# A change to a kernel

A Trainium2 kernel in raw Bass. Each change is traced through the code before it is run; then its result is given, and at the end why.

## The inputs

From the reference program:

~~~python
D_MODEL = 1024
BATCH = 1
SEQ = 512
DEPTH = 2
N_MIXERS = 2
N_CONV_LAYERS = (DEPTH + N_MIXERS - 1) // N_MIXERS
N_ATTN_LAYERS = DEPTH // N_MIXERS
NORM_EPS = 1e-6
CONV_WIDTH = 3
HEAD_DIM = 64
HEADS_PER_GROUP = D_MODEL // HEAD_DIM
DILATED_GROUPS = ((128, 1), (512, 4), (2048, 16))
N_ATTN_GROUPS = len(DILATED_GROUPS)
QKV_WIDTH = N_ATTN_GROUPS * 3 * HEADS_PER_GROUP * HEAD_DIM
ROPE_THETA = 10000.0
N_EXPERT_GROUPS = 4
EXPERTS_PER_GROUP = 4
N_EXPERTS = N_EXPERT_GROUPS * EXPERTS_PER_GROUP
FINE_TOP_K = 2
EXPERT_FF = D_MODEL // 2
kernel_name = "hybrid_shortconv_dilated_attn_hmoe"
_drawn_inputs = setup_inputs
def setup_inputs(seed: int = 0) -> dict:
    key = jax.random.key(seed)
    ks = jax.random.split(key, 20)
    f32 = jnp.float32
    nrm = lambda k, shape, s: jax.random.normal(k, shape, f32) * s
    d_s = D_MODEL ** -0.5
    return {
        "x": nrm(ks[0], (BATCH, SEQ, D_MODEL), 1.0),
        "positions": jnp.broadcast_to(jnp.arange(SEQ, dtype=jnp.int32), (BATCH, SEQ)),
        "norm_mix": 1.0 + nrm(ks[1], (DEPTH, D_MODEL), 0.05),
        "norm_ffn": 1.0 + nrm(ks[2], (DEPTH, D_MODEL), 0.05),
        "norm_final": 1.0 + nrm(ks[3], (D_MODEL,), 0.05),
        "conv_w_in": nrm(ks[4], (N_CONV_LAYERS, D_MODEL, 3 * D_MODEL), d_s),
        "conv_w": nrm(ks[5], (N_CONV_LAYERS, CONV_WIDTH, D_MODEL), CONV_WIDTH ** -0.5),
        "conv_w_out": nrm(ks[6], (N_CONV_LAYERS, D_MODEL, D_MODEL), d_s),
        "attn_w_qkv": nrm(ks[7], (N_ATTN_LAYERS, D_MODEL, QKV_WIDTH), d_s),
        "attn_w_o": nrm(ks[8], (N_ATTN_LAYERS, D_MODEL, D_MODEL), d_s),
        "w_coarse": nrm(ks[9], (DEPTH, D_MODEL, N_EXPERT_GROUPS), d_s),
        "b_coarse": nrm(ks[10], (DEPTH, N_EXPERT_GROUPS), 0.01),
        "w_fine": nrm(ks[11], (DEPTH, N_EXPERT_GROUPS, D_MODEL, EXPERTS_PER_GROUP), d_s),
        "b_fine": nrm(ks[12], (DEPTH, N_EXPERT_GROUPS, EXPERTS_PER_GROUP), 0.01),
        "w_gate": nrm(ks[13], (DEPTH, N_EXPERTS, D_MODEL, EXPERT_FF), d_s),
        "w_up": nrm(ks[14], (DEPTH, N_EXPERTS, D_MODEL, EXPERT_FF), d_s),
        "w_down": nrm(ks[15], (DEPTH, N_EXPERTS, EXPERT_FF, D_MODEL), EXPERT_FF ** -0.5),
    }
def setup_inputs(seed=0):
    import zlib
    import numpy as np
    out = dict(_drawn_inputs(seed))
    spreads = {}
    factors = {'b_coarse': 6.709, 'b_fine': 3.953}
    for name, (base, spread) in spreads.items():
        noise = np.random.default_rng([zlib.crc32(name.encode()), seed]).standard_normal(out[name].shape)
        drawn = base * np.exp(spread * noise) if base else spread * noise
        out[name] = __import__('jax').numpy.asarray(drawn.astype(out[name].dtype))
    for name, factor in factors.items():
        out[name] = (out[name] * factor).astype(out[name].dtype)
    return out
~~~

## The kernel

This version passes the check below. Parts that the changes do not touch are left out, as marked.

~~~python
from contextlib import ExitStack
import numpy as np
import concourse.bass as bass
from concourse import mybir
ALU = mybir.AluOpType
ACT = mybir.ActivationFunctionType
AX = mybir.AxisListType
F = mybir.dt.float32
FR = mybir.dt.float32r
BF = mybir.dt.bfloat16
I32 = mybir.dt.int32
P = 128
D = 1024
S = 512
NT = S // P
KD = D // P
FF = 512
KF = FF // P
NG, NPG = 4, 4
NE = NG * NPG
# ... lines 21 to 25 left out
CAND = NE * NT
MAX_ITEMS = NE + 2 * S // P
MIN_ITEMS = NE
# ... lines 29 to 31 left out
RAW, SPLIT = 3, 2
MRAW, MSPLIT = 6, 3
FIRST_X, LAST_A = 3, 3
U_OUT, U_QKV, U_O, U_END = 12, 16, 52, 56
def build(nc, x, positions, norm_mix, norm_ffn, norm_final, conv_w_in, conv_w, conv_w_out, attn_w_qkv,
# ... lines 37 to 50 left out
    gate_v = w_gate.rearrange("l e (p k) n -> l e p k n", k=KD)
    up_v = w_up.rearrange("l e (p k) n -> l e p k n", k=KD)
    down_v = w_down.rearrange("l e (k p) n -> l e p k n", p=P)
    with ExitStack() as ctx:
# ... lines 55 to 156 left out
        exp512 = keep("exp512", [P, NE])
# ... lines 158 to 198 left out
        e12 = temp("e12", [P, 2, NT, NE])
        apart = temp("apart", [P, NT, NE])
        used = temp("used", [P, NT, NE], FR)
        slot_base = temp("slot_base", [P, NT, NE])
        row_count = temp("row_count", [P, NE])
        row_counts = temp("row_counts", [P, NE, NT], FR)
# ... lines 205 to 233 left out
        split_hi, split_lo, unit_done = sem("split_hi"), sem("split_lo"), sem("unit_done")
# ... lines 235 to 239 left out
        x_turned, x_hi, x_lo = sem("x_turned"), sem("x_hi"), sem("x_lo")
        block_done, u_ready = sem("block_done"), sem("u_ready")
        gated, mix_hi, mix_lo = sem("gated"), sem("mix_hi"), sem("mix_lo")
        c_ready = sem("c_ready")
        proj_done = sem("proj_done")
        h_saved, h_back, qkv_done = sem("h_saved"), sem("h_back"), sem("qkv_done")
        hn_stored = [sem(f"hn_stored{i}") for i in range(2)]
        out_stored = [sem(f"out_stored{i}") for i in range(2)]
        rope_in, qkT_ready, v_ready = sem("rope_in"), sem("qkT_ready"), sem("v_ready")
        trig_turned, trig_moved = sem("trig_turned"), sem("trig_moved")
        scored, masked, expd, p_turned, pt_ready, pv_done, o_stored = (
            sem("scored"), sem("masked"), sem("expd"), sem("p_turned"), sem("pt_ready"),
            sem("pv_done"), sem("o_stored"))
        gap_step, scales_ready, spread, merged = sem("gap_step"), sem("scales_ready"), sem("spread"), sem("merged")
        scales_turned, scales_copied = sem("scales_turned"), sem("scales_copied")
        stat_copied = sem("stat_copied")
        logits_copied, logits_turned = sem("logits_copied"), sem("logits_turned")
        row_scaled, row_gained = sem("row_scaled"), sem("row_gained")
        hi_piece = sem("hi_piece")
        first_half_in = sem("first_half_in")
        mix_gain_in, ident_ready, rstd_turned = sem("mix_gain_in"), sem("ident_ready"), sem("rstd_turned")
        wr_ready, logits_done, ex_in, ex_out, used_ready = (
            sem("wr_ready"), sem("logits_done"), sem("ex_in"), sem("ex_out"), sem("used_ready"))
        pos_done, onehots, list_step, valid_ready, rank_done, item_oh_ready, items_done = (
            sem("pos_done"), sem("onehots"), sem("list_step"), sem("valid_ready"),
            sem("rank_done"), sem("item_oh_ready"), sem("items_done"))
        routed, prefix_done, first_ready = sem("routed"), sem("prefix_done"), sem("first_ready")
        zero_ready, zeroed, x_zeroed = sem("zero_ready"), sem("zeroed"), sem("x_zeroed")
        M = []
        for l in range(2):
            M.append({k: sem(f"m{l}_{k}") for k in (
                "hi", "lo", "done", "rows_in", "turned", "xhi", "xlo", "silu", "act", "aturned", "ahi",
                "alo", "y", "ystored", "col", "dest", "gate_ready", "gate_listed", "last_cols",
                "last_ready", "last_hi", "last_lo", "placed")})
            M[l]["raw_in"] = [sem(f"m{l}_raw_in{i}") for i in range(MRAW)]
            M[l]["pick_in"] = [sem(f"m{l}_pick_in{i}") for i in range(NT)]
        block = ctx.enter_context(nc.Block())
        def product(pe, o, a_hi, a_lo, b_hi, b_lo, first, last):
            pe.matmul(o, a_hi, b_hi, start=first, stop=False)
            pe.matmul(o, a_hi, b_lo, start=False, stop=False)
            return pe.matmul(o, a_lo, b_hi, start=False, stop=last)
        def wait_in_block(eng, c, q, b):
            if b < 3:
                eng.wait_ge(block_done, c * 9 + 3 * q + b + 1)
            else:
                eng.wait_ge(unit_done, c * 6 + SPLIT + 2 * q + 2)
        def spread_bank(hb, s):
            return 4 if s == 0 and hb % 2 else 6
        def parts_of(rev):
            return (2, 0, 1) if rev == 0 else (0, 1, 2)
        def wait_qkv(eng, rev, n, r):
            if r < 3:
                eng.wait_ge(qkv_done, rev * 9 + 3 * n + r + 1)
            else:
                eng.wait_ge(unit_done, rev * 6 + SPLIT + U_QKV + 2 * n + 2)
        def norm_weight(uc, rev, k):
            unit, n = rev * 6 + uc, 4 * (uc % 2) + k
            layer = 0 if unit < U_OUT else 1
            return mix_gain[:, layer, n:n + 1]
        def normed(uc, rev):
            return rev * 6 + uc < U_OUT or U_QKV <= rev * 6 + uc < U_O
        def out_blocks(j):
            return near_o[j // 2][:, 2 * (j % 2):2 * (j % 2) + 2, :].rearrange("p a n -> p (a n)")
        def later_items(eng):
            return eng.value_load(items[0:1, ITEM_COLS:ITEM_COLS + 1], min_val=MIN_ITEMS - 1, max_val=MAX_ITEMS - 1)
        def before_last_item(eng):
            return eng.value_load(items[0:1, ITEM_COLS + 1:ITEM_COLS + 2], min_val=MIN_ITEMS - 2, max_val=MAX_ITEMS - 2)
        def third_last_item(eng):
            return eng.value_load(items[0:1, ITEM_COLS + 2:ITEM_COLS + 3], min_val=MIN_ITEMS - 3, max_val=MAX_ITEMS - 3)
        @block.sync
        def _(sp):
            def dense(uc, rev, src):
                sp.wait_ge(split_lo, rev * 6 + uc + 1)
                sp.sem_inc(sp_passed, 1)
                sp.dma_start(raw[uc % RAW][:, :, :], src).then_inc(raw_in[uc % RAW], 16)
            def unit(l, c, rev, src, view):
                s = M[l]
                sp.wait_ge(s["lo"], rev * 6 + c + 1)
                sp.sem_inc(sp_passed, 1)
                dst = m_raw[c % MRAW][:, :, :]
# ... lines 320 to 346 stand in the diff
                sp.wait_ge(M[l]["ystored"], before_last_item(sp) * 16)
                sp.sem_inc(sp_passed, 1)
                for r in range(NT):
                    sp.wait_ge(M[l]["lo"], later * 6 + (MRAW + 1 + r))
                    sp.sem_inc(sp_passed, 1)
                    for c in range(2):
                        sp.dma_start(y_pick[2 * r + c][:, :], y_dram[l][c * S + r * P:c * S + (r + 1) * P, :]
                                     ).then_inc(M[l]["pick_in"][r], 16)
            def qkv_unit(j, chunk, first):
                part = (2, 0, 1)[j // 2] if first else j // 2
                col = (chunk % NATT) * (3 * D) + (chunk // NATT) * 512 + part * D
                dense(U_QKV + j, chunk, w_qkv_v[:, 4 * (j % 2):4 * (j % 2) + 4, bass.ds(col, 512)])
            def norm_gain(k):
                sp.dma_start(gain[:, :], gains[k].to_broadcast([P, D])).then_inc(gain_in, 16)
            def router_weights(l):
                sp.dma_start(wc_raw[:, :, :], w_coarse[l].rearrange("(p k) g -> p k g", k=KD)).then_inc(router_in, 16)
                for g in range(NG):
                    sp.dma_start(wf_raw[:, g, :, :], w_fine[l, g].rearrange("(p k) e -> p k e", k=KD)
                                 ).then_inc(router_in, 16)
                sp.dma_start(bias_r[:, 0:NG], b_coarse[l:l + 1, :].to_broadcast([P, NG])).then_inc(router_in, 16)
                sp.dma_start(bias_r[:, NG:NG + NE], b_fine[l].rearrange("(o g) e -> o (g e)", o=1)
                             .to_broadcast([P, NE])).then_inc(router_in, 16)
                sp.dma_start(gain_p[:, :], norm_ffn[l].rearrange("(p k) -> p k", k=KD)).then_inc(router_in, 16)
            def conv_unit(uc, c):
                q, kh = uc // 2, uc % 2
                col = c * 512 + (D, 2 * D, 0)[q]
                dense(uc, c, w_in_v[:, 4 * kh:4 * kh + 4, col:col + 512])
            for r in range(NT):
                sp.dma_start(h[:, r, :], x_v[:, r, :]).then_inc(x_in[r], 16)
            sp.dma_start(raw[0][:, 0:2, :], w_in_v[:, 0:2, D:D + 512]).then_inc(first_half_in, 16)
            sp.dma_start(raw[0][:, 2:4, :], w_in_v[:, 2:4, D:D + 512]).then_inc(raw_in[0], 16)
            for c in range(2):
                for uc in range(1 - c, 6):
                    conv_unit(uc, c)
            router_weights(0)
            norm_gain(0)
            for j in range(4):
                dense(U_OUT + j, 0, w_out_v[:, 4 * (j % 2):4 * (j % 2) + 4, 512 * (j // 2):512 * (j // 2) + 512])
                if j < 2:
                    sp.wait_ge(zero_ready, 1)
                    sp.dma_start(y_dram[j].rearrange("(a p) d -> p a d", p=P),
                                 zero_rows[:, :].unsqueeze(1).to_broadcast([P, 2 * S // P, D])).then_inc(zeroed, 16)
            def store_rows(l):
                for r in range(NT):
                    if r < 2:
                        sp.wait_ge(hn_ready, 2 * l + r + 1)
                    else:
                        sp.wait_ge(row_scaled, 2 * l + r - 1)
# ... lines 395 to 403 stand in the diff
            for j in range(1, 3):
                qkv_unit(j, 0, True)
            for r in range(NT):
                sp.wait_ge(h_ready, 4 + r + 1)
                sp.dma_start(h_dram[r], h[:, r, :]).then_inc(h_saved, 16)
            router_weights(1)
            for j in range(3, 6):
                qkv_unit(j, 0, True)
            with sp.Fori(1, 6) as chunk:
                for j in range(6):
                    qkv_unit(j, chunk, False)
            for j in range(4):
                dense(U_O + j, 0, w_o_v[:, 4 * (j // 2):4 * (j // 2) + 4, 512 * (j % 2):512 * (j % 2) + 512])
# ... lines 417 to 425 stand in the diff
                sp.wait_ge(hn_ready, 4 + r + 1)
                sp.dma_start(out_v[:, r, :], hn[r % 2][:, :]).then_inc(out_stored[r % 2], 16)
            for stored in out_stored:
                sp.wait_ge(stored, 32)
        @block.gpsimd
        def _(pool):
            steps = [0]
            def after(ins):
                steps[0] += 1
                ins.then_inc(pool_step, 1)
                pool.wait_ge(pool_step, steps[0])
            def rstd_tile(first, r):
                pool.wait_ge(ssq_ready, first + r + 1)
                after(pool.tensor_scalar(msq[:, r:r + 1], ssq[:, r:r + 1], 1.0 / D, EPS, ALU.mult, ALU.add))
                pool.tensor_tensor(rstd[:, r:r + 1], msq[:, r:r + 1], neghalf[:, :], ALU.pow).then_inc(rstd_ready, 1)
            def rstd_tiles(first):
                for r in range(NT):
                    rstd_tile(first, r)
            after(pool.memset(ident[:, :], 0.0))
            after(pool.affine_select(out=ident[:, :], in_=ident[:, :], compare_op=ALU.not_equal, fill=1.0, base=0,
                                     pattern=[[-1, P]], channel_multiplier=1))
            after(pool.memset(ones[:, :], 1.0))
            pool.tensor_copy(ones_r[:, :], ones[:, :])
            pool.tensor_copy(ident_r[:, :], ident[:, :]).then_inc(ident_ready, 1)
            after(pool.memset(neghalf[:, :], -0.5))
            after(pool.affine_select(out=below[:, :], in_=ones[:, :], compare_op=ALU.is_gt, fill=0.0, base=0,
                                     pattern=[[1, P]], channel_multiplier=-1))
            after(pool.tensor_copy(below_r[:, :], below[:, :]))
            inv = (np.float32(ROPE_THETA) ** (-np.arange(0, HD, 2, dtype=np.float32) / np.float32(HD))).astype(np.float32)
            for j in range(32):
                last = pool.memset(inv_f[:, j:j + 1], float(inv[j]))
            last.then_inc(consts_ready, 1)
            pool.memset(u_pad[:, :, :, 0:1], 0.0)
            after(pool.memset(tie[:, :], 1.1754944e-38))
            for j in range(1, 4):
                pool.memset(tie[:, 4 * j:5 * j], 0.0)
            after(pool.memset(fold[:, :], 0.0))
            for j in range(2):
                after(pool.affine_select(out=fold[:, :], in_=fold[:, :], compare_op=ALU.not_equal, fill=1.0,
                                         base=-20 * j, pattern=[[-1, 20]], channel_multiplier=1))
            pool.iota(cand_at[:, :], pattern=[[P, CAND]], base=0, channel_multiplier=0,
                      allow_small_or_imprecise_dtypes=True)
            pool.iota(cand_key[:, :], pattern=[[1, NE], [NE, NT]], base=0, channel_multiplier=0,
                      allow_small_or_imprecise_dtypes=True)
            for e in range(NE):
                pool.memset(exp512[:, e:e + 1], float(S * e))
            pool.iota(iota_f[:, :], pattern=[[1, P]], base=0, channel_multiplier=0, allow_small_or_imprecise_dtypes=True)
            pool.iota(dest_id[:, :, :], pattern=[[S, 2], [P, NT]], base=-2 * S, channel_multiplier=1, allow_small_or_imprecise_dtypes=True)
            pool.iota(cand_c[:, :], pattern=[[0, 1]], base=0, channel_multiplier=1, allow_small_or_imprecise_dtypes=True)
            pool.iota(row_i[:, :], pattern=[[0, 1]], base=0, channel_multiplier=1)
            pool.iota(dil0[:, :, :], pattern=[[0, 32], [1, 4]], base=0, channel_multiplier=0,
                      allow_small_or_imprecise_dtypes=True).then_inc(consts_ready, 1)
            rstd_tiles(0)
            pool.memset(far_mask[:, 0:P], 0.0)
            after(pool.memset(near_mask[:, :], 0.0))
            for r in range(NT):
                rows = slice(32 * r, 32 * r + 32)
                before, own = near_mask[rows, 0:P], near_mask[rows, P:2 * P]
                before, own = (v.rearrange("p (q a) -> p q a", q=NT) for v in (before, own))
                after(pool.affine_select(out=before, in_=before, compare_op=ALU.is_ge, fill=NEG, base=-r,
                                         pattern=[[1, NT], [4, 32]], channel_multiplier=-4))
                after(pool.affine_select(out=own, in_=own, compare_op=ALU.is_ge, fill=NEG, base=r,
                                         pattern=[[-1, NT], [-4, 32]], channel_multiplier=4))
            pool.affine_select(out=far_mask[:, 0:P], in_=far_mask[:, 0:P], compare_op=ALU.is_ge, fill=NEG, base=0,
                               pattern=[[-1, P]], channel_multiplier=1)
            pool.wait_ge(rows_ready, 1)
            pool.affine_select(out=far_mask[:, P:2 * P], in_=dil[:, :, :].rearrange("p b q -> p (b q)"),
                               compare_op=ALU.is_ge, fill=NEG, base=0, pattern=[[-1, P]], channel_multiplier=1
                               ).then_inc(consts_ready, 1)
            pool.memset(zero_rows[:, :], 0.0).then_inc(zero_ready, 1)
            def moe_rows(l):
                s = M[l]
                pool.wait_ge(first_ready, 3 * l + 3)
                pool.wait_ge(x_zeroed, l + 1)
                pool.wait_ge(zeroed, 32)
                for stored in hn_stored:
                    pool.wait_ge(stored, 32 * (l + 1))
                pool.indirect_dma_start(x_rows[:, :], None, hn_dram,
                                        bass.IndirectOffsetOnAxis(ap=tok_col[:, 0:1], axis=0),
                                        bounds_check=S - 1, oob_is_err=False
                                        ).then_inc(s["rows_in"], 16)
                pool.wait_ge(routed, 2 * l + 2)
                later, before_last = later_items(pool), before_last_item(pool)
                def block_of(i):
                    return pool.value_load(items[0:1, bass.ds(i, 1)], min_val=0, max_val=CAND - 1)
                def gather(i):
                    pool.tensor_copy(tok_col[:, :], tok_list[:, bass.ds(block_of(i), 1)]).then_inc(s["col"], 1)
                    pool.wait_ge(s["col"], i)
                    pool.sem_inc(pool_passed, 1)
                    pool.indirect_dma_start(x_rows[:, :], None, hn_dram,
                                            bass.IndirectOffsetOnAxis(ap=tok_col[:, 0:1], axis=0),
                                            bounds_check=S - 1, oob_is_err=False
                                            ).then_inc(s["rows_in"], 16)
                def store(i):
                    pool.wait_ge(s["y"], i + 2)
                    pool.tensor_copy(dest_col[:, :], dest_list[:, bass.ds(block_of(i), 1)]).then_inc(s["dest"], 1)
                    pool.wait_ge(s["dest"], i + 1)
                    pool.sem_inc(pool_passed, 1)
                    pool.indirect_dma_start(y_dram[l], bass.IndirectOffsetOnAxis(ap=dest_col[:, 0:1], axis=0),
# ... lines 525 to 530 left out
                with pool.Fori(2, later) as i:
# ... lines 532 to 535 left out
                for j in range(2):
                    block = block_of((before_last, later)[j])
                    pool.tensor_copy(last_gate[:, j:j + 1], gate_list[:, bass.ds(block, 1)])
                    pool.tensor_copy(last_tok[:, j:j + 1], tok_list[:, bass.ds(block, 1)]).then_inc(s["last_cols"], 1)
# ... lines 540 to 574 left out
        def _(act):
            def hi(uc, rev=0):
# ... lines 577 to 580 left out
                act.wait_ge(unit_done, rev * 6 + uc + 1)
                if normed(uc, rev):
                    act.wait_ge(mix_gain_in, 16)
                    for k in range(4):
                        if (uc, rev, k) == (0, 0, 2):
                            act.wait_ge(raw_in[0], 16)
                        ins = act.activation(W_hi[uc % SPLIT][:, k, :], raw[uc % RAW][:, k, :], ACT.Copy,
# ... lines 588 to 591 left out
                else:
                    act.activation(W_hi[uc % SPLIT][:, :, :], raw[uc % RAW][:, :, :], ACT.Copy).then_inc(split_hi, 1)
# ... lines 594 to 623 left out
            def m_hi(l, c, rev):
                s = M[l]
# ... lines 626 to 628 left out
            def experts_begin(l):
                act.wait_ge(unit_done, SPLIT + (U_QKV if l == 0 else U_END))
                for c in range(MSPLIT):
                    m_hi(l, c, 0)
            def experts(l):
                s = M[l]
# ... lines 635 to 641 left out
                def silu(i, unit, bank=0):
                    act.wait_ge(s["done"], unit + MSPLIT + 1)
# ... lines 644 to 647 left out
                def last_split(j, unit, banks):
                    act.wait_ge(s["done"], unit + MSPLIT + 1)
# ... lines 650 to 652 left out
                def y_out(unit, stored):
                    act.wait_ge(s["done"], unit + MSPLIT + 1)
# ... lines 655 to 670 left out
                later = later_items(act)
                before_last, third_last = before_last_item(act), third_last_item(act)
# ... lines 673 to 686 left out
                with act.Fori(1, third_last) as before:
                    step(before + 1, stored=before * 16)
                m_hi(l, 6, before_last)
                y_out(before_last * 6 + 3, third_last * 16)
                act_hi(before_last)
                m_hi(l, 7, before_last)
                silu(later, before_last * 6 + 5)
                for c in range(8, 11):
                    m_hi(l, c, before_last)
                act_hi(later, LAST_A)
                m_hi(l, 11, before_last)
                last_split(0, later * 6 + 3, slice(5, 7))
                if l == 0:
                    hi(U_QKV)
                last_split(1, later * 6 + 5, slice(3, 5))
# ... lines 702 to 712 left out
            for c in range(2):
                for q in range(3):
                    hi(2 * q + 2, c)
                    for b in range(4):
                        if q == 2:
                            act.wait_ge(gated, c * 4 + b + 1 + 4)
                            act.activation(mixT_hi[:, bass.ds(c * 4 + b, 1), :].rearrange("p a n -> p (a n)"),
# ... lines 720 to 821 left out
        def _(dve):
# ... lines 823 to 828 left out
            def lo(uc, rev=0):
                if not normed(uc, rev):
                    dve.wait_ge(split_hi, rev * 6 + uc + 1)
                if normed(uc, rev):
                    dve.wait_ge(mix_gain_in, 16)
                    for k in range(4):
# ... lines 835 to 839 left out
                        ins = dve.scalar_tensor_tensor(
                            out=W_lo[uc % SPLIT][:, k, :], in0=raw[uc % RAW][:, k, :],
                            scalar=norm_weight(uc, rev, k),
                            in1=W_hi[uc % SPLIT][:, k, :].bitcast(F), op0=ALU.mult, op1=ALU.subtract)
                    ins.then_inc(split_lo, 1)
                else:
                    dve.tensor_tensor(W_lo[uc % SPLIT][:, :, :], raw[uc % RAW][:, :, :],
                                      W_hi[uc % SPLIT][:, :, :].bitcast(F), ALU.subtract).then_inc(split_lo, 1)
            def residual_add(which, u0, c, r):
                if r < 3:
                    dve.wait_ge(proj_done, 6 * which + 3 * c + r + 1)
                else:
                    dve.wait_ge(unit_done, SPLIT + u0 + (2 * c + 2 if which == 0 else c + 3))
# ... lines 853 to 907 left out
            def route(l, stage):
# ... lines 909 to 946 left out
                after(dve.tensor_tensor(slot_base[:, :, :], ps[:, 5, 0:64].rearrange("p (r e) -> p r e", r=NT),
                                        exp512[:, :].unsqueeze(1).to_broadcast([P, NT, NE]), ALU.add))
                after(dve.tensor_tensor(e12[:, :, :, :], e12[:, :, :, :],
                                        slot_base[:, :, :].unsqueeze(1).to_broadcast([P, 2, NT, NE]), ALU.mult))
# ... lines 951 to 992 left out
            def gate_values(l):
# ... lines 994 to 1001 left out
                for c in range(2):
                    after(dve.tensor_tensor(blk_gate[:, c], cand_at[:, :].unsqueeze(1).to_broadcast([P, NT, CAND]),
                                            bc(cand_f[:, c], CAND), ALU.is_equal))
                    dve.tensor_tensor(blk_gate[:, c], blk_gate[:, c], bc(gates[:, c], CAND), ALU.mult
                                      ).then_inc(M[l]["gate_ready"], 1)
            def m_lo(l, c, rev):
                s = M[l]
# ... lines 1009 to 1011 left out
            def experts(l):
                s = M[l]
# ... lines 1014 to 1023 left out
                def act_mul(i, unit, bank=1):
                    dve.wait_ge(s["silu"], i + 1)
                    dve.wait_ge(s["done"], unit + MSPLIT + 1)
# ... lines 1027 to 1045 left out
                later, before_last = later_items(dve), before_last_item(dve)
                with dve.Fori(1, later) as i:
# ... lines 1048 to 1056 left out
                m_lo(l, 6, before_last)
                act_lo(later - 1)
                for c in range(7, 10):
                    m_lo(l, c, before_last)
                act_mul(later, later * 6 + 1)
# ... lines 1062 to 1066 left out
                m_lo(l, 10, before_last)
                act_lo(later, LAST_A)
                m_lo(l, 11, before_last)
                dve.wait_ge(s["ystored"], before_last * 16)
                last_split(l, 0, slice(5, 7))
            def last_split(l, j, banks):
                dve.wait_ge(M[l]["last_hi"], j + 1)
                dve.scalar_tensor_tensor(out=last_lo[j][:, :].rearrange("p (a n) -> p a n", a=2), in0=ps[:, banks, :],
                                         scalar=last_gate[:, j:j + 1],
                                         in1=last_hi[j][:, :].bitcast(F).rearrange("p (a n) -> p a n", a=2),
                                         op0=ALU.mult, op1=ALU.subtract).then_inc(M[l]["last_lo"], 1)
            def stored_rows(l, r, c):
                dve.wait_ge(M[l]["pick_in"][r], 32)
                return dve.scalar_tensor_tensor(out=h[:, r, :], in0=y_pick[2 * r + c][:, :],
                                                scalar=gates[:, c, r:r + 1], in1=h[:, r, :], op0=ALU.mult, op1=ALU.add)
            def last_rows(l, r):
                dve.wait_ge(M[l]["placed"], r + 1)
# ... lines 1084 to 1130 left out
            for l in range(2):
                dve.sem_inc(M[l]["lo"], MRAW)
# ... lines 1133 to 1170 left out
            after(dve.tensor_scalar(own_key[:, :], row_mf[:, :], float(NE), None, ALU.mult))
# ... lines 1172 to 1241 left out
            out_rows(0, U_OUT, 0, 1)
# ... lines 1243 to 1377 left out
        def _(pe):
# ... lines 1379 to 1387 left out
            def project(u0, l, xh, xl, split, halves, order, between=None):
                for j, (c, kh) in enumerate(order):
# ... lines 1390 to 1393 left out
                    for r in range(NT):
                        if u == U_OUT:
# ... lines 1396 to 1410 left out
                        if r == NT - 1:
                            ins.then_inc(unit_done, 1)
                        if between:
                            between(j, r)
            def router(l):
# ... lines 1416 to 1437 left out
                pe.matmul(ps[:, 5, 0:NT * NE], below_r[:, :], used[:, :, :].rearrange("p r e -> p (r e)"), start=True,
                          stop=False)
                for q in range(NT - 1):
                    ins = pe.matmul(ps[:, 5, NE * (q + 1):NT * NE], ones_r[:, :],
                                    used[:, q, :].unsqueeze(1).to_broadcast([P, NT - 1 - q, NE]), start=False,
# ... lines 1443 to 1467 left out
            def experts(l):
                s = M[l]
# ... lines 1470 to 1473 left out
                def turn_x(i, halves=False):
                    pe.wait_ge(s["rows_in"], i * 16 + 16)
# ... lines 1476 to 1528 left out
                later, before_last = later_items(pe), before_last_item(pe)
                with pe.Fori(1, later) as i:
# ... lines 1531 to 1541 left out
                pe.wait_ge(s["xlo"], later + 2)
                up_unit(4, before_last * 6, 0)
                turn_act(before_last)
                for j in range(1, 4):
                    up_unit(4 + j, before_last * 6, j)
                pe.wait_ge(s["alo"], later)
                pe.wait_ge(s["y"], later)
                down_unit(8, before_last * 6, 0)
                turn_act(later)
                down_unit(9, before_last * 6, 1)
                pe.wait_ge(s["alo"], later + 1)
                down_unit(4, later * 6, 0, ah1, al1, (3, 4))
                down_unit(5, later * 6, 1, ah1, al1, (3, 4))
# ... lines 1555 to 1566 left out
            pe.sem_inc(unit_done, SPLIT)
            pe.sem_inc(gated, 4)
            for l in range(2):
                pe.sem_inc(M[l]["done"], MSPLIT)
                pe.sem_inc(M[l]["y"], 1)
# ... lines 1572 to 1578 left out
            for c in range(2):
                for q in range(3):
                    for kh in range(2):
# ... lines 1582 to 1593 left out
                        ins.then_inc(unit_done, 1)
# ... lines 1595 to 1600 left out
            project(U_OUT, 0, mixT_hi, mixT_lo, mix_lo, (4, 8), ((0, 0), (0, 1), (1, 0), (1, 1)))
# ... lines 1602 to 1688 left out
            def first_chunk():
                for r, kh in ((0, 0), (0, 1), (1, 0), (1, 1), (2, 0), (3, 0), (2, 1), (3, 1)):
# ... lines 1691 to 1698 left out
                    if r == NT - 1:
                        ins.then_inc(unit_done, 1)
# ... lines 1701 to 1722 left out
            for s in range(2):
                for g in range(NATT):
                    for n, p in enumerate(parts_of(s * 3 + g)):
                        for kh in range(2 if s + g + n else 0):
# ... lines 1727 to 1750 left out
                            ins.then_inc(unit_done, 1)
# ... lines 1752 to 1772 left out
~~~

## The check

Each version is built for the chip and then run in the instruction-level simulator with its race detector on. The run must end, and the outputs must be finite and agree with the reference within bounds. A version can fail by a data race, a semaphore race, a deadlock, NaN or inf, wrong values, a read of memory that it has not written, or a refusal by the build. The simulator fills memory that was never written with NaN and refuses most reads of bytes that still belong to an earlier tile.

## Change 1, to the kernel above

~~~diff
--- before.py
+++ after.py
@@ -320,27 +320,43 @@
                 if view:
                     dst = dst.rearrange("p a n -> p (a n)").rearrange("p (k n) -> p k n", k=2)
                 sp.dma_start(dst, src).then_inc(s["raw_in"][c % MRAW], 16)
-            def gate_up(l, e, c, rev):
-                for j in range(4):
-                    if c == 4 and j == 2:
-                        sp.wait_ge(M[l]["rows_in"], 16)
-                    w = (gate_v if j < 2 else up_v)[l, bass.ds(e, 1)].rearrange("e p k n -> (e p) k n")
-                    unit(l, c + j, rev, w[:, 4 * (j % 2):4 * (j % 2) + 4, :], False)
+            def gate(l, e, c, rev):
+                for j in range(2):
+                    w = gate_v[l, bass.ds(e, 1)].rearrange("e p k n -> (e p) k n")
+                    unit(l, c + j, rev, w[:, 4 * j:4 * j + 4, :], False)
+            def up(l, e, c, rev):
+                for j in range(2):
+                    w = up_v[l, bass.ds(e, 1)].rearrange("e p k n -> (e p) k n")
+                    unit(l, c + j, rev, w[:, 4 * j:4 * j + 4, :], False)
             def down(l, e, c, rev):
                 for j in range(2):
                     w = down_v[l, bass.ds(e, 1)].rearrange("e p k n -> (e p) k n")
                     unit(l, c + j, rev, w[:, 2 * j:2 * j + 2, :], True)
+            def first_weights(l):
+                gate(l, 0, 0, 0)
+                up(l, 0, 2, 0)
+                if l == 0:
+                    sp.wait_ge(unit_done, SPLIT + U_OUT + 3)
+                    sp.wait_ge(zeroed, 32)
+                gate(l, 1, 4, 0)
             def later_weights(l):
+                sp.wait_ge(M[l]["rows_in"], 16)
                 with sp.Fori(0, NE - 2) as i:
-                    gate_up(l, i + 1, 4, i)
+                    up(l, i + 1, 6, i)
                     down(l, i, 8, i)
+                    gate(l, i + 2, 10, i)
+                if l == 1:
+                    norm_gain(2)
                 sp.wait_ge(routed, 2 * l + 2)
                 def expert(i):
                     return sp.value_load(items[0:1, bass.ds(i, 1)], min_val=0, max_val=CAND - 1) // NPG
-                later = later_items(sp)
-                with sp.Fori(NE - 2, later) as i:
-                    gate_up(l, expert(i + 1), 4, i)
+                later, before_last = later_items(sp), before_last_item(sp)
+                with sp.Fori(NE - 2, before_last) as i:
+                    up(l, expert(i + 1), 6, i)
                     down(l, expert(i), 8, i)
+                    gate(l, expert(i + 2), 10, i)
+                up(l, expert(later), 6, before_last)
+                down(l, expert(before_last), 8, before_last)
                 down(l, expert(later), 4, later)
             def y_back(l):
                 later = later_items(sp)
@@ -395,9 +411,8 @@
                     sp.dma_start(hn_dram[r * P:(r + 1) * P, :], hn[r % 2][:, :]).then_inc(hn_stored[r % 2], 16)
             sp.wait_ge(mix_lo, 8)
             sp.wait_ge(consts_ready, 3)
-            gate_up(0, 0, 0, 0)
+            first_weights(0)
             store_rows(0)
-            sp.wait_ge(zeroed, 32)
             later_weights(0)
             qkv_unit(0, 0, True)
             y_back(0)
@@ -417,9 +432,8 @@
             sp.wait_ge(x_lo, 16)
             sp.dma_start(h[:, :, :], h_dram.rearrange("r p d -> p r d")).then_inc(h_back, 16)
             norm_gain(1)
-            gate_up(1, 0, 0, 0)
+            first_weights(1)
             store_rows(1)
-            norm_gain(2)
             later_weights(1)
             y_back(1)
             for r in range(NT):
~~~

### Trace

1. Hunks in order.
- Hunk 1 replaces `gate_up` with `gate` and `up`, adds `first_weights`, and shifts the gate load of item i+2 into trip i. It touches the `m_raw` slots, `raw_in`, `lo`, `rows_in`, `unit_done`, `zeroed`, `items`, and `gain` through `norm_gain(2)`.
- Hunk 2 calls `first_weights(0)` and drops `sp.wait_ge(zeroed, 32)` from after `store_rows(0)`.
- Hunk 3 calls `first_weights(1)` and drops `norm_gain(2)` from before `later_weights(1)`.

2. Is the global unit order the same? A unit's number is rev*6 + c.
- Before: 0..3 for expert 0, then in trip i gate(i+1) at 6i+4 and 6i+5, up(i+1) at 6i+6 and 6i+7, down(i) at 6i+8 and 6i+9.
- After: gate 0 at 0,1; up 0 at 2,3; gate 1 at 4,5. Trip 0 gives up 1 at 6,7, down 0 at 8,9, gate 2 at 10,11. Trip 1 gives up 2 at 12,13, down 1 at 14,15, gate 3 at 16,17.
- Before, gate 2 in trip 1 was 6+4 = 10, so the numbers agree.
- Slot: `c % MRAW` for c = 10, 11 is 4, 5, as for c = 4, 5. Wait: 6i+10+1 equals 6(i+1)+4+1.
Slots, semaphores and wait values match unit for unit.

3. The join of the two loops. The last static trip is i = 13: up 14 at 84,85, down 13, gate 15 at 88,89. The old code loaded gate 15 as `expert(15)`, read from `items`. Is items[15] always expert 15? `cand_key` uses `pattern=[[1, NE], [NE, NT]]`, so block 0 of experts 0..15 has keys 0..15, ahead of every second block. `MIN_ITEMS = NE` suggests that all sixteen are present, and a candidate's `// NPG` gives its expert. The ranking lines are left out, but the passing code already takes items 0..14 as experts 0..14, and the key rule extends to 15.

4. The dynamic tail. Take later = 17, before_last = 16. Trips are i = 14, 15.
- i = 14: up(expert(15)) at 90,91, down(expert(14)), gate(expert(16)) at 94,95.
- i = 15: up(expert(16)), down(expert(15)), gate(expert(17)) at 100,101.
- After the loop: up(expert(17)) with c = 6, rev = 16 is 102,103; down(expert(16)) is 104,105; down(expert(17)) with c = 4, rev = 17 is 106,107.
PE's tail uses `down_unit(8, before_last * 6, 0)` and `down_unit(4, later * 6, ...)`, which are 104 and 106. They agree.

5. The smallest list: later = 15, before_last = 14, so `sp.Fori(NE - 2, before_last)` has equal bounds, where the old loop ran at least once. This may well be the usual case, since 1024 assignments over 16 experts average 64 against a block of 128. With no trip, the tail gives up 15 at 90,91, down 14 at 92,93, down 15 at 94,95, and gate 15 came from trip 13. That is complete. An extra trip would overrun the counts, but only if the loop tested its bound at the bottom. No printed line shows that, so it stays a risk and not a finding.

6. Index bounds. i+2 is at most later, at most 23. The columns `ITEM_COLS + 0..2` lie beyond the list, so even a one-larger bound stays in the tensor. `gate(l, i + 2, ...)` in the static loop reaches 15 of 16 experts. `before_last_item(sp)` is already used in `y_back`. `sp.wait_ge(routed, 2 * l + 2)` still precedes every read of `items`.

7. Can gate 1's early load block the SP queue? Units 4 and 5 wait for lo >= 5 and 6. The DVE runs `dve.sem_inc(M[l]["lo"], MRAW)` with MRAW = 6, so both are met from the start. `unit_done` must reach 2+12+3 = 17: PE gives SPLIT = 2, and units 0..14 supply 15. All four `U_OUT` loads are issued on SP earlier, and units 12..14 need nothing from `store_rows`. `zeroed` 32 comes from two DMAs already issued. No cycle appears.

8. Who held the bytes of slots 4 and 5? Formerly `store_rows` stood ahead of them, with `hn_ready` and `row_scaled`, which followed the output projection, and at l = 0 `zeroed` 32 stood there too. Now at l = 0 the stand-ins are unit 14 done and `zeroed` 32. The third `U_OUT` unit is (c, kh) = (1, 0), the last reader of k blocks 0..3 of `mixT_hi` and `mixT_lo`; half of such a tensor is 4*512*4 = 8 KiB, one slot. `zero_rows` is read only by the `zeroed` DMAs. The guard therefore fits an overlay on those, though the allocation lines are left out.

9. At l = 1 neither guard runs, so only `x_lo` 16 and program order precede units 4 and 5. Are the bytes then live? `mixT` and `zero_rows` have had no printed reader since layer 0. If slots 4 and 5 shared `W_hi[0]`, unit 54 would still read it; but `experts_begin` holds the expert splits for `SPLIT + U_END`, a wait that suits split targets and not raw slots. Slots 0..3 were already filled at this point. The deciding allocation is not printed; no printed line shows a conflict.

10. The moved `rows_in` wait. It was before up of trip 0 and repeated on each trip; now it stands once at the head of `later_weights`, still between units 5 and 6. `rows_in` only rises, so repeats were already met. The first gather needs `hn_stored` 32*(l+1), supplied by `store_rows(l)`, which is issued before `later_weights(l)`. It can be met.

11. `norm_gain(2)` now follows the static loop of layer 1. The overwrite of `gain` moves later, still after layer 1's reads. Its readers are the final norms, after the experts; SP reaches it at expert 13's loads, which depend on no final norm. `gain_in` still goes 16, 32, 48 in order.

12. The dropped `zeroed` wait at hunk 2 is inside `first_weights(0)`, still before `later_weights(0)`, and Pool has its own `pool.wait_ge(zeroed, 32)`. The Trainium skill's DMA page says DMAs on one queue are not ordered by it and that the completion semaphore gives the order; here each slot refill still waits for `lo`, and each slot has its own `raw_in`.

13. Weighing: the schedule is the same unit sequence, regrouped, with two slots filled earlier. The riskiest access is the early write of slots 4 and 5, closed at l = 0 by `sp.wait_ge(unit_done, SPLIT + U_OUT + 3)` and `sp.wait_ge(zeroed, 32)`. At l = 1 a hidden overlay could make a race, ranked ahead of the zero-trip loop. The forecast is a pass.

Verdict before the run: it passes the check (chance of passing: 75 in 100).

### Result

The version failed with a data race.

~~~text
RaceCondition: Single-core race (core 0)
WRITE(m_raw0_64) without proper synchronization with prior op READ(m_raw0_64) which is DVE instruction #392, but this WRITE is only synchronized with DVE instructions through #391. The current op is SDMA packets on HWDGE queue of SP (qSPDynamicHW) engines 0,1,2,3,4,5,6,7,8,9,10,11,12,13,14,15 (#132 on engine 0).
Prior Instruction I-3886 : DVE TensorTensor wait:S[m0_hi]>=R[DVE_tmp_3883] out=[dt.float32r@W_lo0_54_set:[[2048, 128], [1, 2048]]] in=[dt.float32@m_raw0_64_set:[[2048, 128], [1, 2048]], dt.float32@W_hi0_52_set:[[2048, 128], [1, 2048]]] op=AluOpType.subtract  update:S[m0_lo]++1
Current Instruction I-531 :  SP DMACopy out=[dt.float32@m_raw0_64_set:[[2048, 128], [1, 2048]], R64[SP_bcreg0_lo:SP_bcreg0_hi]] in=[dt.float32@in_w_up_dram_set:R[SP_tmp_529][[4096, 128], [1, 2048]], R64[SP_bcreg0_lo:SP_bcreg0_hi]] queue=qSPDynamicHW mode=Copy oob_is_err=True cce_op=AluOpType.bypass single_packet=False ant_dge_precooked=True  update:S[m0_raw_in0]+=16
~~~

## Trying a fix

Step 5's extra trip occurred: `sp.Fori(NE - 2, before_last)` ran with 14 and 14. It raised `m0_lo`'s wait to 96, through unit 89; the tail's unit 90 refilled `m_raw0` unordered with DVE #392. Starting at `NE - 3` guarantees one genuine trip; units remain unchanged.

~~~diff
--- before.py
+++ after.py
@@ -342,5 +342,5 @@
             def later_weights(l):
                 sp.wait_ge(M[l]["rows_in"], 16)
-                with sp.Fori(0, NE - 2) as i:
+                with sp.Fori(0, NE - 3) as i:
                     up(l, i + 1, 6, i)
                     down(l, i, 8, i)
@@ -352,5 +352,5 @@
                     return sp.value_load(items[0:1, bass.ds(i, 1)], min_val=0, max_val=CAND - 1) // NPG
                 later, before_last = later_items(sp), before_last_item(sp)
-                with sp.Fori(NE - 2, before_last) as i:
+                with sp.Fori(NE - 3, before_last) as i:
                     up(l, expert(i + 1), 6, i)
                     down(l, expert(i), 8, i)
~~~

With `before_last` at least 14, the dynamic loop starts at 13 and always has a real trip, so unit 90 is loaded once. The `routed` wait comes one trip earlier, and items 13 to 15 supply their experts; both should hold before the expert work. A likelier remaining danger is the unguarded early fill of slots 4 and 5 at layer 1, which the first fault would have hidden. A pass remains more likely. Chance of passing: 84 in 100.

The patched version passed the check.

The run confirms that giving the dynamic loop a genuine trip removes the race, and no layer 1 fault appears; the patched version was not run on a chip. The patch cures the fault. Against change 1 it adds one earlier wait: up 14, down 13 and gate 15 now also wait for `routed`. That `routed` can be reached without those units, 84 to 89, rests on lines left out; that the run ended is evidence for it. `norm_gain(2)` also moves one trip earlier. The other printed loops with run-time bounds are never empty, so none needs mending. Neither hunk was tested alone.

## Why change 1 failed

The deciding rule is that a `Fori` with equal run-time bounds runs its body once. It comes from the result; no printed line states it. Before the change the dynamic loop went from 14 to `later`, which is at least 15, so it was never empty.

A chip would likely be harmed (not run). Slot 0 gets the same bytes again, but the extra `gate(l, expert(i + 2), 10, i)` puts items[16]'s gate weights into slots 4 and 5 under numbers 94 and 95 and raises `raw_in`. `down(l, expert(later), 4, later)` reuses those numbers, so its readers can take gate bytes.

The trace in hindsight. Step 5 reached the place, then dropped it: "An extra trip would overrun the counts, but only if the loop tested its bound at the bottom." It counted on an empty range skipping the body, though it called this list length perhaps the usual case. The printed evidence was the contrast with the old bounds and the other printed loops, `Fori(1, third_last)`, `Fori(2, later)`, `Fori(1, later)`, none empty at `MIN_ITEMS`.

Step 6's "i+2 is at most later" is false in that trip: 16 against 15. Step 2's "match unit for unit" covers non-empty loops only. Step 13's "the schedule is the same unit sequence" fails for the same reason: at 16 items unit numbers 90 to 95 are issued twice. Step 13 ranked the layer 1 overlay of step 9 ahead; the patched version keeps those lines and passes, so the check finds no such fault.

To carry over. When a change peels a trip off a `Fori` with run-time bounds, put the smallest allowed bound in; if the range can be empty, trace one body anyway and see whether the tail then reuses slots under waits already met.
